# A change to a kernel

A Trainium2 kernel in raw Bass. Each change is traced through the code before it is run; then its result is given, and at the end why.

## The inputs

From the reference program:

~~~python
D_MODEL = 1024
BATCH = 1
SEQ = 256
DEPTH = 2
HEAD_DIM = 64
N_HEADS_GDN = 6
N_HEADS_DSW = 6
N_HEADS_SB = 4
D_GDN = N_HEADS_GDN * HEAD_DIM
D_DSW = N_HEADS_DSW * HEAD_DIM
D_SB = N_HEADS_SB * HEAD_DIM
D_MIX = D_GDN + D_DSW + D_SB
CONV_WIDTH = 4
GDN_CHUNK = 64
DSW_CONFIGS = ((128, 1), (512, 4), (2048, 16))
SB_BLOCK = 128
D_FF = 2816
N_EXPERTS = 8
TOP_K = 2
MOE_D_FF = 3584
PLE_DIM = 256
N_DENSE = (DEPTH + 1) // 2
N_MOE = DEPTH // 2
RMS_EPS = 1e-6
IN_SPLITS = (D_GDN,) * 4 + (N_HEADS_GDN,) * 2 + (D_DSW,) * 3 + (D_SB,) * 3
D_IN = 4 * D_GDN + 2 * N_HEADS_GDN + 3 * D_DSW + 3 * D_SB
kernel_name = 'hybrid_gdn_dilated_stickbreaking_moe'
F32 = jnp.float32
_drawn_inputs = setup_inputs
def setup_inputs(seed: int = 0) -> dict:
    key = jax.random.key(seed)
    ks = jax.random.split(key, 24)
    def nrm(k, shape, scale):
        return scale * jax.random.normal(k, shape, F32)
    dt = jnp.exp(jax.random.uniform(ks[6], (DEPTH, N_HEADS_GDN), F32, math.log(1e-3), math.log(1e-1)))
    return {
        'x': nrm(ks[0], (BATCH, SEQ, D_MODEL), 1.0),
        'p': nrm(ks[1], (DEPTH, BATCH, SEQ, PLE_DIM), 1.0),
        'attn_norm_w': 1.0 + nrm(ks[2], (DEPTH, D_MODEL), 0.02),
        'w_in': nrm(ks[3], (DEPTH, D_MODEL, D_IN), D_MODEL ** -0.5),
        'conv_w': nrm(ks[4], (DEPTH, CONV_WIDTH, 3 * D_GDN), CONV_WIDTH ** -0.5),
        'a_log': jnp.log(jax.random.uniform(ks[5], (DEPTH, N_HEADS_GDN), F32, 1.0, 16.0)),
        'dt_bias': dt + jnp.log(-jnp.expm1(-dt)),
        'gdn_norm_w': 1.0 + nrm(ks[7], (DEPTH, HEAD_DIM), 0.02),
        'dsw_norm_w': 1.0 + nrm(ks[8], (DEPTH, HEAD_DIM), 0.02),
        'sb_norm_w': 1.0 + nrm(ks[9], (DEPTH, HEAD_DIM), 0.02),
        'w_out': nrm(ks[10], (DEPTH, D_MIX, D_MODEL), D_MIX ** -0.5),
        'ffn_norm_w': 1.0 + nrm(ks[11], (DEPTH, D_MODEL), 0.02),
        'ffn_w1': nrm(ks[12], (N_DENSE, D_MODEL, D_FF), D_MODEL ** -0.5),
        'ffn_w3': nrm(ks[13], (N_DENSE, D_MODEL, D_FF), D_MODEL ** -0.5),
        'ffn_w2': nrm(ks[14], (N_DENSE, D_FF, D_MODEL), D_FF ** -0.5),
        'router_w': nrm(ks[15], (N_MOE, D_MODEL, N_EXPERTS), D_MODEL ** -0.5),
        'moe_w1': nrm(ks[16], (N_MOE, N_EXPERTS, D_MODEL, MOE_D_FF), D_MODEL ** -0.5),
        'moe_w3': nrm(ks[17], (N_MOE, N_EXPERTS, D_MODEL, MOE_D_FF), D_MODEL ** -0.5),
        'moe_w2': nrm(ks[18], (N_MOE, N_EXPERTS, MOE_D_FF, D_MODEL), MOE_D_FF ** -0.5),
        'ple_proj': nrm(ks[19], (DEPTH, PLE_DIM, D_MODEL), PLE_DIM ** -0.5),
        'ple_norm_w': 1.0 + nrm(ks[20], (DEPTH, D_MODEL), 0.02),
        'ple_gate': nrm(ks[21], (DEPTH, D_MODEL, D_MODEL), D_MODEL ** -0.5),
        'final_norm_w': 1.0 + nrm(ks[22], (D_MODEL,), 0.02),
    }
def setup_inputs(seed=0):
    import zlib
    import numpy as np
    out = dict(_drawn_inputs(seed))
    spreads = {}
    factors = {'gdn_norm_w': 18.714,
     'dsw_norm_w': 8.245,
     'sb_norm_w': 9.881,
     'ple_norm_w': 200.0,
     'final_norm_w': 22.621,
     'ffn_norm_w': 4.719}
    for name, (base, spread) in spreads.items():
        noise = np.random.default_rng([zlib.crc32(name.encode()), seed]).standard_normal(out[name].shape)
        drawn = base * np.exp(spread * noise) if base else spread * noise
        out[name] = jnp.asarray(drawn.astype(out[name].dtype))
    for name, factor in factors.items():
        out[name] = (out[name] * factor).astype(out[name].dtype)
    return out
~~~

## The kernel

This version passes the check below. Parts that the changes do not touch are left out, as marked.

~~~python
from contextlib import ExitStack
import numpy as np
import concourse.bass as bass
from concourse import mybir
ALU = mybir.AluOpType
ACT = mybir.ActivationFunctionType
F32 = mybir.dt.float32
F32R = mybir.dt.float32r
I32 = mybir.dt.int32
AX_X = mybir.AxisListType.X
P = 128
T, D = 256, 1024
NB = T // P
# ... lines 14 to 21 left out
NE, TOPK, MFF = 8, 2, 3584
NJ = MFF // 512
# ... lines 24 to 29 left out
MORE = T * TOPK // (P + 1)
NI = NE + MORE + 1
# ... lines 32 to 36 left out
HEAD_PARTS = ((DG, HW, 0), (0, HG, NB * HW), (DG + DW, HS, NB * (HW + HG)))
OUT_CHUNKS = (3, 4, 5, 0, 1, 2, 6, 7)
NLEV = 7
# ... lines 40 to 43 left out
        self.sem, self.k = sem, 0
    def up(self):
        self.k += 1
        return 1
# ... lines 48 to 50 left out
class Tiles:
    def __init__(self):
        self.at, self.filled, self.drained, self.last, self.phase = {}, 0, {"v": 0, "a": 0}, {}, "before"
    def add(self, key, bank, who):
        self.filled += 1
        for w in who:
            self.drained[w] += 1
        before = self.last.get(bank)
        self.at[key] = dict(bank=bank, filled=self.filled, before=before, phase=self.phase,
                            back=int(self.phase == "after" and before["phase"] == "round"),
                            drained={w: self.drained[w] for w in who})
        self.last[bank] = self.at[key]
    def drain(self, key, who):
        for w in who:
            self.drained[w] += 1
        self.at[key]["drained"] = {w: self.drained[w] for w in who}
# ... lines 67 to 83 left out
    def add(key, who):
        t.add(key, n[0] % 8, who)
        n[0] += 1
# ... lines 87 to 107 left out
    for kind in ("KK", "QK"):
# ... lines 109 to 124 left out
    for key, who in (("W0", "v"), ("CS", "v"), ("S", "a"), ("CS", "v"), ("KS0", "v"), ("KS1", "v"), ("CS", "v"),
                     ("QS0", "a"), ("QS1", "a"), ("CS", "v"), ("W1", "v"), ("O0", "a"), ("O1", "v")):
# ... lines 127 to 137 left out
def ple_tiles(t, L):
# ... lines 139 to 142 left out
    for m in range(2):
        for b in range(NB):
            t.drain(("PP", L, b, m), "v")
# ... lines 146 to 148 left out
def gather_tiles(t, when):
    t.add(("GA", when, 0), 2, "av")
    t.add(("GA", when, 1), 3, "av")
def round_tiles(t, last):
    ph = "last" if last else "each"
# ... lines 154 to 161 stand in the diff
        t.add(("A", ph, 0), 0, "a")
    for m in range(2):
# ... lines 164 to 173 stand in the diff
    norm_tiles(t, 1)
    for f in range(NF):
        t.add(("H", f), f % 4, "av")
# ... lines 177 to 181 left out
    norm_tiles(t, 4)
    t.add(("LG",), 4, "a")
    t.add(("LT",), 6, "v")
# ... lines 185 to 191 stand in the diff
    round_tiles(t, False)
    per_fill = t.filled - t.base_filled
    per_drain = {w: t.drained[w] - t.base[w] for w in "va"}
    for tile in t.at.values():
        if tile["phase"] == "round" and tile["before"]["phase"] == "before":
            tile["before"], tile["back"] = t.last[tile["bank"]], 1
    t.filled, t.drained, t.phase = t.base_filled, dict(t.base), "after"
# ... lines 199 to 201 left out
def plan_loads(tiles):
    order, until, turn = [], {}, {}
    early = [0]
    def add(key, tile, signal=False, behind=None):
        order.append(key)
        if signal:
            early[0] += 1
            until[key] = ("signal", early[0])
        else:
            until[key] = ("tile", tile)
        turn[key] = tiles.at[behind or tile]["filled"]
# ... lines 213 to 230 left out
    def group(ph, j, kinds="AB"):
        for kind in kinds:
# ... lines 233 to 247 left out
    before, signals = len(order), early[0]
    rest_of_item("each")
    each = order[before:]
# ... lines 251 to 254 left out
    last = len(order) - before
    ple_loads(add, 1)
    after = order[before:]
    return dict(before=order[:before], each=each, after=after, last=last, until=until, turn=turn,
                per_signal=per_signal)
def expert_place(key):
    kind, _, j, half = key
# ... lines 262 to 267 left out
        add(("PG", L, m, 1), ("PG", L, 1, m))
CONSTS = {}
# ... lines 270 to 276 stand in the diff
def shape_constants():
    c = np.zeros((P, NCONST), np.float32)
    i = np.arange(P)
    def put(name, value):
        a, w = CONSTS[name]
        c[:, a:a + w] = np.asarray(value, np.float32).reshape(-1, w)
# ... lines 283 to 287 left out
    put("slots", np.tile(i, (P, 1)))
# ... lines 289 to 297 left out
    put("mult", m)
    b = i[:, None] < i[None, :]
    put("earlier", np.concatenate([b, np.ones((P, P)), b], 1))
    put("lower8", np.tile((np.arange(NE)[None, :] < np.arange(NE)[:, None]).reshape(1, -1), (P, 1)))
# ... lines 302 to 307 stand in the diff
COL_ROUTER = COL_CONV + DEPTH * CQ * CONV
NCOL = COL_ROUTER + KC * NE
# ... lines 310 to 312 left out
def build(nc, x, stream, experts, columns, rows, final_w, consts, out):
# ... lines 314 to 316 left out
    in_round, after = plan["before"] + plan["each"], plan["before"] + plan["after"]
# ... lines 318 to 321 left out
    with ExitStack() as ctx:
        def sb(name, shape, dt=F32):
            return ctx.enter_context(nc.sbuf_tensor(name, shape, dt))
        def sem(name):
            return ctx.enter_context(nc.semaphore(name))
# ... lines 327 to 335 left out
        hn = sb("hn", [P, NB, D])
        with nc.sbuf_tensor("attn", [P, 2 * KC * T], F32) as attn:
            pass
        xh = sb("xh", [P, KC * T], F32R)
        xl = sb("xl", [P, KC * T], F32R)
        gh = sb("gh", [P, 2, T], F32R)
# ... lines 342 to 347 stand in the diff
        off, place = 0, {}
        for k, w in sizes.items():
            place[k] = (off, w)
            off += w
        work = sb("work", [P, off])
# ... lines 353 to 355 left out
        def cc(name, start=0, width=None):
            a, w = CONSTS[name]
            return cst[:, a + start:a + start + (w - start if width is None else width)]
        def col(n):
            return cols[:, n:n + 1]
        ident, ones = cc("ident"), cc("ones")
# ... lines 362 to 371 left out
        dec, mt, xt, xi = area("dec"), area("mt"), area("xt"), area("xi")
# ... lines 373 to 383 left out
        def part(start, width):
            return work[:, start:start + width]
# ... lines 386 to 392 left out
        pick = part(4096, 256).rearrange("p (b s) -> p b s", b=NB)
        pickg = part(4352, 256).rearrange("p (b s) -> p b s", b=NB)
        back = part(4608, 256)
        logits = part(4608, 256)[0:NE]
        ysb = part(4864, 1024)
        R0 = 5888
# ... lines 399 to 402 left out
        oidx = part(R0 + 28, 8)
        rank = part(R0 + 36, 16).rearrange("p (b e) -> p b e", b=NB)
        sel = part(R0 + 52, 16).rearrange("p (b e) -> p b e", b=NB)
        gate = part(R0 + 68, 16).rearrange("p (b e) -> p b e", b=NB)
        exl = part(R0 + 84, 16).rearrange("p (b e) -> p b e", b=NB)
        cum = part(R0 + 100, 24)
        pos1 = part(R0 + 124, 16).rearrange("p (b e) -> p b e", b=NB)
        tabf = part(R0 + 140, 8)
# ... lines 411 to 419 stand in the diff
        s_in, s_small, s_cst = sem("x_landed"), sem("small_inputs_landed"), sem("constants_landed")
        s_fw = sem("final_weight_landed")
        s_land = [sem(f"weights_landed_{i}") for i in range(RING)]
        s_fill = sem("psum_filled")
        s_used = sem("weights_used_within_a_tile")
        s_hi, s_lo = sem("weights_upper_part_ready"), sem("weights_split")
        s_free = {"v": sem("psum_drained_by_vector"), "a": sem("psum_drained_by_scalar")}
        s_out = sem("output_written")
        s_vstep, s_astep, s_pstep = sem("vector_step"), sem("scalar_step"), sem("gpsimd_step")
        s_sumsq, s_rstd = sem("row_squares_summed"), sem("row_rstd_ready")
        s_hn = {"v": sem("hn_block1_ready"), "a": sem("hn_block0_ready")}
# ... lines 431 to 441 left out
        s_ple = sem("ple_added")
        s_ffg = sem("dense_product_split")
# ... lines 444 to 449 stand in the diff
        def through(count, it, per):
            return count if it is None else it * per + count
        def filled(eng, key, it=None, back=0):
            eng.wait_ge(s_fill, through(tiles.at[key]["filled"] - back * per_fill, it, per_fill))
        def drained(eng, key, who, it=None, back=0):
            eng.wait_ge(s_free[who], through(tiles.at[key]["drained"][who] - back * per_drain[who], it, per_drain[who]))
# ... lines 456 to 465 left out
                now = tiles.at[key]["filled"]
# ... lines 467 to 470 left out
        def split_upper(n, it):
            nc.scalar.wait_ge(s_land[n % RING], through(16 * (n // RING + 1), it, 16 * laps))
            nc.scalar.copy(whi[:, n % RING, :], raw[:, n % RING, :]).then_inc(s_hi, 1)
        def split_lower(n, it):
            nc.vector.wait_ge(s_hi, through(n + 1, it, per_load))
            nc.vector.tensor_tensor(wlo[:, n % RING, :], raw[:, n % RING, :], whi[:, n % RING, :].bitcast(F32),
                                    ALU.subtract).then_inc(s_lo, 1)
        def ready(eng, key, it=None):
            eng.wait_ge(s_lo, through(load_at[key] + 1, it, per_load))
# ... lines 480 to 489 left out
        def _(sp):
# ... lines 491 to 494 left out
            def load(src, order, n, it=None):
                if n >= RING:
# ... lines 497 to 499 left out
                    else:
                        sp.wait_ge(s_used, through(what, it, per_signal))
# ... lines 502 to 516 left out
            sp.wait_ge(s_tab, 1)
# ... lines 518 to 535 left out
        def _(pool):
# ... lines 537 to 552 left out
            def mixers(L):
# ... lines 554 to 561 left out
                for lev in range(NLEV):
                    if lev == NLEV - 1:
                        head_rstd(L, 0)
                    for g in range(GS):
# ... lines 566 to 572 left out
                        m = cc("levels", lev * P, P).unsqueeze(1).broadcast_to([P, 3, P])
                        nc.gpsimd.tensor_tensor(cm[:, GW * g:GW * g + GW].rearrange("p (s i) -> p s i", s=3),
                                                mt[:, GW * g:GW * g + GW].rearrange("p (s i) -> p s i", s=3),
# ... lines 576 to 588 stand in the diff
            if occ in (1, 4):
                drained(eng, ("WO", occ // 3, b, 1), "v")
# ... lines 591 to 597 stand in the diff
        def _(act):
            st = Count(s_astep)
            split = Split(split_upper)
            def norm(occ, items=None):
# ... lines 602 to 612 left out
                nc.scalar.activation(hn[:, 0, :], h[:, 0, :], ACT.Copy,
                                     scale=area("rstd", 0, 1)).then_inc(s_hn["a"], 1)
# ... lines 615 to 634 left out
            def mixers(L):
# ... lines 636 to 721 left out
                nc.scalar.copy(s1, bank(("S", L), 0, 192)).then_inc(s_free["a"], 1)
# ... lines 723 to 733 left out
                nc.scalar.copy(o[:, 0, 0:DG], bank(("O0", L), 0, DG)).then_inc(s_free["a"], 1)
# ... lines 735 to 737 left out
                for c in range(4):
                    filled(act, ("OT", L, c))
                    nc.scalar.copy(xh[:, 512 * c:512 * c + 512], bank(("OT", L, c))).then_inc(s_free["a"], 1)
# ... lines 741 to 762 left out
            nc.scalar.copy(rh, cols[:, COL_ROUTER:NCOL]).then_inc(s_router, 1)
# ... lines 764 to 769 left out
            nc.scalar.copy(logits, bank(("LG",), 0, T)[0:NE]).then_inc(s_free["a"], 1)
# ... lines 771 to 773 left out
            def gathered(when, it):
                if when == "each":
                    filled(act, ("B", when, NJ - 1), it)
                for half in range(2):
                    filled(act, ("GA", when, half), it)
                    for q in range(4):
                        k = 4 * half + q
# ... lines 781 to 789 stand in the diff
                nc.scalar.activation(ms[j % 2], bank(key), ACT.Silu).then_inc(s_free["a"], 1)
            def turned(ph, j, it):
                filled(act, ("TT", ph, j), it)
                nc.scalar.copy(mTh[j % 2], bank(("TT", ph, j))).then_inc(s_free["a"], 1)
            def rest_of_item(ph, it):
                for j in range(1, NJ):
                    if j > 2:
                        drained(act, ("B", ph, j - 2), "v", it)
                    elif j == 2:
                        drained(act, ("B", "each", 0), "v", it, 1)
# ... lines 800 to 802 left out
                    if j < NJ - 1:
                        split.behind(("B", ph, j), it)
# ... lines 805 to 810 stand in the diff
                    drained(act, ("B", ph, NJ - 1), "v", it)
                    silu(ph, 0, it)
# ... lines 813 to 829 stand in the diff
            items = act.value_load(table[0:1, MORE + 3:MORE + 4], min_val=NE - 1, max_val=NE - 1 + MORE)
            split.in_round()
            with act.Fori(0, items) as i:
                rest_of_item("each", i)
# ... lines 834 to 839 left out
        def _(dve):
            st = Count(s_vstep)
            split = Split(split_lower)
            def step():
                dve.wait_ge(st.sem, st.n)
            def norm(occ, items=None):
                dve.wait_ge(s_rstd, occ + 1)
                nc.vector.tensor_scalar(hn[:, 1, :], h[:, 1, :], area("rstd", 1, 1), None, ALU.mult).then_inc(s_hn["v"], 1)
# ... lines 848 to 856 left out
            def lower_part(key, hi, lo, it=None):
                drained(dve, key, "a", it)
                nc.vector.tensor_tensor(lo, bank(key), hi.bitcast(F32), ALU.subtract).then_inc(s_free["v"], 1)
# ... lines 860 to 886 left out
            def decays(L):
# ... lines 888 to 891 left out
                nc.vector.tensor_tensor(area("gx", 6, 6), area("gc", 12, 6), area("gc", 0, 6),
                                        ALU.subtract).then_inc(st.sem, st.up())
# ... lines 894 to 930 left out
            def delta(L):
# ... lines 932 to 979 left out
                        nc.vector.tensor_tensor(prob[:, k, :], prob[:, k, :], cc("mult"), ALU.mult).then_inc(s_dpr, 1)
# ... lines 981 to 1002 left out
                for lev in range(1, NLEV):
                    for g in range(GS):
                        at = slice(GW * g, GW * g + GW)
                        last = lev == NLEV - 1
# ... lines 1007 to 1060 left out
            def head_columns(n):
                first, count, _ = HEAD_PARTS[n]
# ... lines 1063 to 1090 left out
            def add_to_residual(key, b, m, it=None):
                filled(dve, key, it)
                v = h[:, b, 512 * m:512 * m + 512]
                nc.vector.tensor_tensor(v, v, bank(key), ALU.add).then_inc(s_free["v"], 1)
# ... lines 1095 to 1111 left out
                            ins = nc.vector.tensor_copy(att[:, c - CQ, :], bank(("I", L, t), T * (c % 2), T))
# ... lines 1113 to 1149 left out
            for f in range(NF):
# ... lines 1151 to 1157 left out
                nc.vector.tensor_tensor(gl[:, f % 2, :], ffp[f % 2], gh[:, f % 2, :].bitcast(F32),
                                        ALU.subtract).then_inc(s_ffg, 1)
# ... lines 1160 to 1165 left out
            nc.vector.tensor_tensor(rl, cols[:, COL_ROUTER:NCOL], rh.bitcast(F32), ALU.subtract).then_inc(s_router, 1)
            split.behind(("Y2", 1, 1))
            ple(0)
# ... lines 1169 to 1181 stand in the diff
            nc.vector.tensor_reduce(top, lg, AX_X, ALU.max).then_inc(st.sem, st.up())
            other = [lg[:, b, :].unsqueeze(1).broadcast_to([P, NE, NE]) for b in range(NB)]
            own = [lg[:, b, :].unsqueeze(2).broadcast_to([P, NE, NE]) for b in range(NB)]
            lower8 = cc("lower8").rearrange("p (e f) -> p e f", e=NE)
            for b in range(NB):
                nc.vector.tensor_tensor(pairs[0][:, b], other[b], own[b], ALU.is_gt).then_inc(st.sem, st.up())
# ... lines 1188 to 1191 left out
            nc.vector.tensor_tensor(exl, lg, top.unsqueeze(2).broadcast_to([P, NB, NE]), ALU.subtract).then_inc(s_lsub, 1)
# ... lines 1193 to 1196 left out
            nc.vector.tensor_reduce(rank, pairs[0], AX_X, ALU.add).then_inc(st.sem, st.up())
            step()
            nc.vector.tensor_scalar(sel, rank, TOPK - 0.5, None, ALU.is_lt).then_inc(s_sel, 1)
            dve.wait_ge(s_sel, 1)
            dve.wait_ge(s_lex, 1)
            nc.vector.tensor_tensor(exl, exl, sel, ALU.mult).then_inc(st.sem, st.up())
            step()
            nc.vector.tensor_reduce(den, exl, AX_X, ALU.add).then_inc(st.sem, st.up())
# ... lines 1205 to 1212 left out
            nc.vector.tensor_tensor(pos1, cum[:, 0:16].rearrange("p (b e) -> p b e", b=NB), sel,
                                    ALU.mult).then_inc(st.sem, st.up())
            step()
# ... lines 1216 to 1222 stand in the diff
                                    ALU.mult).then_inc(st.sem, st.up())
            step()
            nc.vector.tensor_reduce(oidx, pairs[0][:, 0], AX_X, ALU.add).then_inc(st.sem, st.up())
            step()
            shape = [P, MORE + 1, NE]
            nc.vector.tensor_tensor(osel, oidx.unsqueeze(1).broadcast_to(shape), cc("item").unsqueeze(2).broadcast_to(shape),
                                    ALU.is_equal).then_inc(st.sem, st.up())
            step()
            nc.vector.tensor_tensor(osel, osel, over.unsqueeze(1).broadcast_to(shape), ALU.mult).then_inc(st.sem, st.up())
# ... lines 1232 to 1237 left out
            nc.vector.tensor_tensor(oprd[:, 4], osel, cc("expert").unsqueeze(1).broadcast_to(shape),
                                    ALU.mult).then_inc(st.sem, st.up())
            nc.vector.tensor_reduce(tabf[:, MORE + 2:MORE + 3], over, AX_X, ALU.add).then_inc(st.sem, st.up())
            step()
            nc.vector.tensor_reduce(posi[:, :, NE:NI], oprd[:, 0:2], AX_X, ALU.add).then_inc(st.sem, st.up())
            nc.vector.tensor_reduce(gati[:, :, NE:NI], oprd[:, 2:4], AX_X, ALU.add).then_inc(st.sem, st.up())
            nc.vector.tensor_reduce(tabf[:, 1:MORE + 2], oprd[:, 4], AX_X, ALU.add).then_inc(st.sem, st.up())
            nc.vector.tensor_scalar(tabf[:, 0:1], tabf[:, MORE + 2:MORE + 3], 0.0, NE - 1.0, ALU.mult,
                                    ALU.add).then_inc(st.sem, st.up())
            nc.vector.tensor_scalar(tabf[:, MORE + 3:MORE + 4], tabf[:, MORE + 2:MORE + 3], NE - 1.0, None,
                                    ALU.add).then_inc(st.sem, st.up())
            step()
            nc.vector.tensor_scalar(posi[:, :, NE:NI], posi[:, :, NE:NI], -1.0 - P, None,
# ... lines 1251 to 1256 stand in the diff
                    for q in range(4):
                        k = 4 * half + q
                        ins = nc.vector.scalar_tensor_tensor(out=xl[:, P * k:P * k + P], in0=bank(("GA", when, half), P * q, P),
# ... lines 1260 to 1269 left out
            def rest_of_item(ph, it):
                for j in range(1, NJ):
                    turned(ph, j - 1, it)
                    split.behind(("A", ph, j), it)
# ... lines 1274 to 1279 stand in the diff
                turned(ph, NJ - 1, it)
                if ph == "each":
                    split.behind(("B", ph, NJ - 1), it)
                    split.behind(("A", ph, 0), it)
                    split.behind(("YY", ph, 1), it)
# ... lines 1285 to 1295 stand in the diff
            product("first", 0, None)
            split.behind(("B", "first", 0))
            dve.wait_ge(s_tab, 1)
# ... lines 1299 to 1308 stand in the diff
            dve.wait_ge(s_rstd, 7)
            dve.wait_ge(s_fw, 16)
# ... lines 1311 to 1314 left out
        def _(pe):
            def opened(key, it=None):
                before = tiles.at[key]["before"]
                if before is None:
                    return
                back = tiles.at[key]["back"]
                for who, count in before["drained"].items():
                    pe.wait_ge(s_free[who], through(count - back * per_drain[who], it, per_drain[who]))
            def norm(occ, items=None):
                for c in range(4):
                    opened(("T", occ, c), items)
                    if c == 0:
                        pe.wait_ge(s_hn["a"], occ + 1)
                        pe.wait_ge(s_hn["v"], occ + 1)
# ... lines 1329 to 1331 left out
                    ins.then_inc(s_fill, 1)
# ... lines 1333 to 1342 left out
            def both_blocks(keys, name, width, items=None, turned=None):
                for half in range(2):
                    ready(pe, name + (half,), items)
                    for b, key in enumerate(keys):
# ... lines 1347 to 1354 left out
                        if half:
                            ins.then_inc(s_fill, 1)
# ... lines 1357 to 1508 left out
                         lambda k: ps[lanes(k), tiles.at[("S", L)]["bank"], HD * (k // 2):HD * (k // 2) + HD])
# ... lines 1510 to 1559 left out
            def ple(L, items=None):
                ready(pe, ("PP", L), items)
                for m in range(2):
                    for b in range(NB):
# ... lines 1564 to 1568 left out
                        ins.then_inc(s_fill, 1)
# ... lines 1570 to 1576 left out
            def dense_down(f):
                pe.wait_ge(s_ffg, f + 1)
                ready(pe, ("w2", f // 2))
                for m in range(2):
                    for b in range(NB):
# ... lines 1582 to 1585 left out
                        if f == NF - 1:
                            ins.then_inc(s_fill, 1)
                if f % 2 and f < NF - 1:
                    ins.then_inc(s_used, 1)
            for f in range(NF):
# ... lines 1591 to 1597 left out
                ins.then_inc(s_fill, 1)
# ... lines 1599 to 1610 left out
            ins.then_inc(s_fill, 1)
# ... lines 1612 to 1615 left out
            ins.then_inc(s_fill, 1)
            opened(("POS",))
            pe.wait_ge(s_sel, 1)
            pe.matmul(bank(("POS",), 0, NE), cc("upto"), sel[:, 0, :], start=True, stop=True)
            for start in (NE, 2 * NE):
                pe.matmul(bank(("POS",), start, NE), ones, sel[:, 0, :], start=True, stop=False)
# ... lines 1622 to 1642 stand in the diff
                opened(key, it)
                for half in range(2):
                    ready(pe, key + (half,), it)
                    for q in range(4):
                        k = 4 * half + q
                        ins = product(bank(key), x_part(P * k, P), weights(key + (half,), 512 * q, 512), k == 0, k == KC - 1)
                    ins.then_inc(s_fill if half else s_used, 1)
            def turn(ph, j, it):
# ... lines 1651 to 1653 left out
                ins.then_inc(s_fill, 1)
            def down(ph, j, it):
# ... lines 1656 to 1659 left out
                for half in range(2):
                    ready(pe, ("C", ph, j, half), it)
                    for m in range(2):
# ... lines 1663 to 1667 left out
                        if j == NJ - 1 and half:
                            ins.then_inc(s_fill, 1)
                    if j < NJ - 1 or half == 0:
                        ins.then_inc(s_used, 1)
            def rest_of_item(ph, it):
                for j in range(1, NJ):
                    up("A", ph, j, it)
                    if j == 1:
                        drained(pe, ("B", "each", 0), "v", it, 1)
# ... lines 1677 to 1684 stand in the diff
                turn(ph, NJ - 1, it)
                if ph == "each":
                    drained(pe, ("GA", ph, 1), "v", it)
                    up("A", ph, 0, it)
# ... lines 1689 to 1707 stand in the diff
            pe.wait_ge(s_tab, 1)
            items = pe.value_load(table[0:1, MORE + 3:MORE + 4], min_val=NE - 1, max_val=NE - 1 + MORE)
            with pe.Fori(0, items) as i:
# ... lines 1711 to 1735 left out
        kind = key[0]
# ... lines 1737 to 1744 left out
        if kind in ("WO", "PG"):
# ... lines 1746 to 1760 left out
    for key in plan["each"]:
        n, (kind, _, j, half) = expert_place(key), key
# ... lines 1763 to 1788 left out
~~~

## The check

Each version is built for the chip and then run in the instruction-level simulator with its race detector on. The run must end, and the outputs must be finite and agree with the reference within bounds. A version can fail by a data race, a semaphore race, a deadlock, NaN or inf, wrong values, a read of memory that it has not written, or a refusal by the build. The simulator fills memory that was never written with NaN and refuses most reads of bytes that still belong to an earlier tile.

## Change 1, to the kernel above

~~~diff
--- before.py
+++ after.py
@@ -154,8 +154,11 @@
     for j in range(1, NJ):
         t.add(("A", ph, j), 2 * (j % 2), "a")
         t.add(("TT", ph, j - 1), 6 + (j - 1) % 2, "av")
-        if j == NJ - 1 and not last:
-            gather_tiles(t, ph)
+        if j == NJ - 1:
+            if last:
+                t.add(("GT",), 2, "a")
+            else:
+                gather_tiles(t, ph)
         t.add(("B", ph, j), 2 * (j % 2) + 1, "v")
     t.add(("TT", ph, NJ - 1), 6 + (NJ - 1) % 2, "av")
     if not last:
@@ -164,10 +167,9 @@
         t.add(("YY", ph, m), 4 + m, "a")
     if not last:
         t.add(("B", ph, 0), 1, "v")
-    for m, b, bank in ((0, 0, 2), (0, 1, 6), (1, 0, 7), (1, 1, 3)):
-        t.add(("SC", ph, b, m), bank, "v")
-    if not last:
-        t.add(("GT", ph), 0, "a")
+    if last:
+        for m, b, bank in ((0, 0, 2), (0, 1, 6), (1, 0, 7), (1, 1, 3)):
+            t.add(("SC", b, m), bank, "v")
 def plan_tiles():
     t = Tiles()
     mixer_tiles(t, 0)
@@ -185,7 +187,6 @@
     t.add(("POS",), 5, "v")
     gather_tiles(t, "first")
     t.add(("A", "first", 0), 0, "a")
-    t.add(("GT", "first"), 6, "a")
     t.add(("B", "first", 0), 1, "v")
     t.base_filled, t.base = t.filled, dict(t.drained)
     t.phase = "round"
@@ -270,7 +271,7 @@
 _at = 0
 for _name, _w in (("ident", P), ("ones", P), ("upto", P), ("from", P), ("headsum", P), ("slots", P),
                   ("levels", NLEV * P), ("dist", 384), ("mult", 384), ("earlier", 384), ("lower8", NE * NE),
-                  ("expert", NE), ("item", MORE + 1), ("eps", 1)):
+                  ("expert", NE), ("item", MORE + 1), ("eps", 1), ("token", NB)):
     CONSTS[_name] = (_at, _w)
     _at += _w
 NCONST = _at
@@ -302,6 +303,7 @@
     put("expert", np.tile(np.arange(NE), (P, 1)))
     put("item", np.tile(np.arange(MORE + 1), (P, 1)))
     put("eps", np.full((P, 1), EPS))
+    put("token", i[:, None] + P * np.arange(NB)[None, :])
     return c
 COL_NORM = lambda occ: occ * KC
 COL_CONV = 3 * DEPTH * KC
@@ -342,6 +344,14 @@
         gl = sb("gl", [P, 2, T], F32R)
         rh, rl = gh[:, 0, 0:KC * NE], gl[:, 0, 0:KC * NE]
         table = sb("table", [1, 8], I32)
+        token = sb("token", [P, NB], I32)
+        to_slot = sb("to_slot", [P, NB * TOPK], I32)
+        to_y = sb("to_y", [P, NB * TOPK], I32)
+        slot_token = sb("slot_token", [P, NI], I32)
+        now_token = sb("now_token", [P, 1], I32)
+        x_rows = nc.dram_tensor("x_rows", (T, D), F32, kind="Internal").ap()
+        y_rows = nc.dram_tensor("y_rows", (1 + NI * P, D), F32, kind="Internal").ap()
+        slots_dram = nc.dram_tensor("slots_dram", (P * NI, 1), I32, kind="Internal").ap()
         sizes = dict(xc=CQ * (T + 3) + 1, qkv=CQ * T, att=CA * T, z=NB * DG, dva=NB * HW * (HD + 1), sva=NB * DS,
                      dec=1536, mt=1536, xt=1536, xi=1536, ab=24, em=30, lnp=12, beta=12, g=12, gc=18, xa=12,
                      e1=24, gx=12, eg=12, ss=64, rs=68, rstd=2, nm=12, rden=12)
@@ -411,9 +421,24 @@
         posi = part(R0 + 148, NB * NI).rearrange("p (b i) -> p b i", b=NB)
         gati = part(R0 + 148 + NB * NI, NB * NI).rearrange("p (b i) -> p b i", b=NB)
         pairs = [part(R0 + 200 + 128 * i, 128).rearrange("p (b e f) -> p b e f", b=NB, e=NE) for i in range(2)]
-        osel = part(R0 + 456, (MORE + 1) * NE).rearrange("p (r e) -> p r e", e=NE)
-        oprd = part(R0 + 456 + 32, 5 * (MORE + 1) * NE).rearrange("p (a r e) -> p a r e", a=5, e=NE)
-        assert R0 + 456 + 192 <= place["z"][0]
+        osel = part(R0 + 460, (MORE + 1) * NE).rearrange("p (r e) -> p r e", e=NE)
+        oprd = part(R0 + 460 + 32, 5 * (MORE + 1) * NE).rearrange("p (a r e) -> p a r e", a=5, e=NE)
+        ranked = part(R0 + 460 + 192, TOPK * 16).rearrange("p (k b e) -> p k b e", k=TOPK, b=NB)
+        item_of = part(R0 + 460 + 224, 16).rearrange("p (b e) -> p b e", b=NB)
+        past = part(R0 + 460 + 240, 16).rearrange("p (b e) -> p b e", b=NB)
+        moved = part(R0 + 460 + 256, NE)
+        chosen = part(R0 + 460 + 264, 6 * 16).rearrange("p (a k b e) -> p a k b e", a=3, k=TOPK, b=NB)
+        of_rank = part(R0 + 460 + 360, 12).rearrange("p (a k b) -> p a k b", a=3, k=TOPK)
+        slot_row = part(R0 + 460 + 372, 4)
+        y_row = part(R0 + 460 + 376, 4)
+        y_kept = part(R0 + 460 + 380, 4)
+        y_limit = part(R0 + 460 + 384, 1)
+        assert R0 + 460 + 385 <= place["z"][0]
+        rest = part(place["xt"][0], 3 * D)
+        yg = [rest[:, D * i:D * i + D] for i in range(3)] + [part(place["z"][0], D)]
+        xg = hn[:, 0, :]
+        nil = part(place["z"][0], D)
+        row_gate = part(R0 + 200 + 256, NB * TOPK)
         f0 = place["dec"][0]
         finw = part(f0, D)
         res = part(f0 + D, NB * D).rearrange("p (b c) -> p b c", b=NB)
@@ -444,6 +469,10 @@
         s_router = sem("router_weights_split")
         s_lsub, s_lex = sem("router_logits_shifted"), sem("router_exponentials_ready")
         s_sel, s_tab, s_pick = sem("experts_selected"), sem("item_table_ready"), sem("item_selection_ready")
+        s_nil, s_zero = sem("zeros_ready"), sem("tables_zeroed")
+        s_xrow, s_rows, s_slot = sem("normalised_rows_written"), sem("row_numbers_ready"), sem("slots_written")
+        s_stok, s_now = sem("slot_tokens_landed"), sem("item_tokens_ready")
+        s_xg, s_yw, s_yg = sem("item_rows_landed"), sem("item_results_written"), sem("earlier_results_landed")
         s_res = sem("result_ready")
         def bank(key, start=0, width=512):
             return ps[:, tiles.at[key]["bank"], start:start + width]
@@ -576,13 +605,60 @@
                                                 m, ALU.mult).then_inc(s_cm, 1)
                 head_rstd(L, 1)
                 head_rstd(L, 2)
+            def zeros():
+                nc.gpsimd.memset(slot_token[:, :], 0).then_inc(s_nil, 1)
+                nc.gpsimd.memset(nil, 0.0).then_inc(s_nil, 1)
+                pool.wait_ge(s_nil, 2)
+                pool.dma_start(slots_dram.rearrange("(p i) c -> p (i c)", p=P), slot_token[:, :]).then_inc(s_zero, 16)
+                pool.dma_start(y_rows[0:1, :], nil[0:1, :]).then_inc(s_yw, 16)
+                pool.wait_ge(s_zero, 16)
+                pool.wait_ge(s_yw, 16)
+            def slots():
+                pool.wait_ge(s_rows, 2)
+                for b in range(NB):
+                    for k in range(TOPK):
+                        n = NB * k + b
+                        pool.indirect_dma_start(slots_dram, bass.IndirectOffsetOnAxis(ap=to_slot[:, n:n + 1], axis=0),
+                                                token[:, b:b + 1], None).then_inc(s_slot, 16)
+                pool.wait_ge(s_slot, 16 * NB * TOPK)
+                pool.dma_start(slot_token[:, :], slots_dram.rearrange("(p i) c -> p (i c)", p=P)).then_inc(s_stok, 16)
+                pool.wait_ge(s_stok, 16)
+            def item_rows(it):
+                filled(pool, ("GA", "each", 1), it, 1)
+                nc.gpsimd.tensor_copy(now_token[:, :], slot_token[:, bass.ds(it + 1, 1)]).then_inc(s_now, 1)
+                pool.wait_ge(s_now, it + 1)
+                y_at = pool.snap(it * P + 1)
+                pool.indirect_dma_start(xg, None, x_rows, bass.IndirectOffsetOnAxis(ap=now_token[:, 0:1], axis=0)).then_inc(
+                    s_xg, 16)
+                return y_at
+            def item_results(it, y_at):
+                drained(pool, ("YY", "each", 1), "a", it)
+                pool.dma_start(y_rows[bass.ds(y_at, P), :], ysb).then_inc(s_yw, 16)
+                pool.wait_ge(s_yw, it * 16 + 32)
+            def earlier_results():
+                for n in range(NB * TOPK):
+                    pool.indirect_dma_start(yg[n], None, y_rows,
+                                            bass.IndirectOffsetOnAxis(ap=to_y[:, n:n + 1], axis=0)).then_inc(s_yg, 16)
             nc.gpsimd.memset(area("rs", 32, 32), -0.5).then_inc(st.sem, st.up())
             pool.wait_ge(st.sem, st.n)
+            zeros()
             mixers(0)
             rstd(1)
             rstd(2)
             mixers(1)
             rstd(4)
+            for who in "av":
+                pool.wait_ge(s_hn[who], 5)
+            pool.dma_start(x_rows.rearrange("(b p) c -> p b c", p=P), hn[:, :, :]).then_inc(s_xrow, 16)
+            slots()
+            pool.wait_ge(s_xrow, 16)
+            filled(pool, ("GA", "first", 1))
+            pool.wait_ge(s_tab, 1)
+            items = pool.value_load(table[0:1, MORE + 3:MORE + 4], min_val=NE - 1, max_val=NE - 1 + MORE)
+            with pool.Fori(0, items) as i:
+                y_at = item_rows(i)
+                item_results(i, y_at)
+            earlier_results()
             rstd(5)
             rstd(6)
         def residual_ready(eng, occ, b, items):
@@ -591,7 +667,7 @@
             elif occ == 2:
                 drained(eng, ("Y2", b, 1), "v")
             elif occ == 5:
-                drained(eng, ("SC", "last", b, 1), "v", items)
+                drained(eng, ("SC", b, 1), "v", items)
             elif occ in (3, 6):
                 eng.wait_ge(s_ple, 4 * (occ // 3) - 1 + b)
         @block.scalar
@@ -781,9 +857,9 @@
                         ins = nc.scalar.activation(xh[:, P * k:P * k + P], bank(("GA", when, half), P * q, P), ACT.Copy,
                                                    scale=col(COL_NORM(4) + k))
                     ins.then_inc(s_free["a"], 1)
-            def scatter_matrix(when, it):
-                filled(act, ("GT", when), it)
-                nc.scalar.copy(back, bank(("GT", when), 0, T)).then_inc(s_free["a"], 1)
+            def scatter_matrix(it):
+                filled(act, ("GT",), it)
+                nc.scalar.copy(back, bank(("GT",), 0, T)).then_inc(s_free["a"], 1)
             def silu(ph, j, it):
                 key = ("A", ph, j)
                 filled(act, key, it)
@@ -805,6 +881,8 @@
                 if ph == "each":
                     gathered(ph, it)
                     split.behind(("B", ph, NJ - 1), it, most=2)
+                else:
+                    scatter_matrix(it)
                 turned(ph, NJ - 1, it)
                 if ph == "each":
                     split.behind(("B", ph, NJ - 1), it)
@@ -813,17 +891,16 @@
                     split.behind(("A", ph, 0), it)
                 else:
                     split.behind(("B", ph, NJ - 1), it)
+                act.wait_ge(s_yw, through(16, it, 16))
                 for m in range(2):
                     filled(act, ("YY", ph, m), it)
                     nc.scalar.copy(ysb[:, 512 * m:512 * m + 512], bank(("YY", ph, m))).then_inc(s_free["a"], 1)
                 if ph == "each":
                     split.behind(("YY", ph, 1), it)
-                    scatter_matrix(ph, it)
                     split.behind(("B", ph, 0), it)
             gathered("first", None)
             silu("first", 0, None)
             split.behind(("A", "first", 0))
-            scatter_matrix("first", None)
             split.behind(("B", "first", 0))
             drained(act, ("B", "first", 0), "v")
             act.wait_ge(s_tab, 1)
@@ -1169,13 +1246,53 @@
             mixers(1)
             norm(4)
             split.behind(("WO", 1, 1, 1))
-            def selection(i):
+            def first_selection():
                 for b in range(NB):
-                    p = posi[:, b, bass.ds(i, 1)] if not isinstance(i, int) else posi[:, b, i:i + 1]
-                    g = gati[:, b, bass.ds(i, 1)] if not isinstance(i, int) else gati[:, b, i:i + 1]
-                    nc.vector.tensor_scalar(pick[:, b, :], cc("slots"), p, None, ALU.is_equal)
-                    ins = nc.vector.tensor_scalar(pickg[:, b, :], cc("slots"), p, g, ALU.is_equal, ALU.mult)
+                    ins = nc.vector.tensor_scalar(pick[:, b, :], cc("slots"), posi[:, b, 0:1], None, ALU.is_equal)
                 ins.then_inc(s_pick, 1)
+            def last_selection(i):
+                for b in range(NB):
+                    ins = nc.vector.tensor_scalar(pickg[:, b, :], cc("slots"), posi[:, b, bass.ds(i, 1)],
+                                                  gati[:, b, bass.ds(i, 1)], ALU.is_equal, ALU.mult)
+                ins.then_inc(s_pick, 1)
+            def row_numbers():
+                nc.vector.tensor_copy(token[:, :], cc("token")).then_inc(st.sem, st.up())
+                nc.vector.tensor_scalar(ranked[:, 0], rank, 0.5, None, ALU.is_lt).then_inc(st.sem, st.up())
+                nc.vector.tensor_scalar(past, pos1, P + 0.5, None, ALU.is_gt).then_inc(st.sem, st.up())
+                nc.vector.scalar_tensor_tensor(out=moved, in0=oidx, scalar=float(NE), in1=cc("expert"), op0=ALU.add,
+                                               op1=ALU.subtract).then_inc(st.sem, st.up())
+                step()
+                nc.vector.tensor_tensor(ranked[:, 1], sel, ranked[:, 0], ALU.subtract).then_inc(st.sem, st.up())
+                nc.vector.tensor_tensor(item_of, past, moved.unsqueeze(1).broadcast_to([P, NB, NE]),
+                                        ALU.mult).then_inc(st.sem, st.up())
+                nc.vector.scalar_tensor_tensor(out=past, in0=past, scalar=-float(P), in1=pos1, op0=ALU.mult,
+                                               op1=ALU.add).then_inc(st.sem, st.up())
+                step()
+                nc.vector.tensor_tensor(item_of, item_of, cc("expert").unsqueeze(1).broadcast_to([P, NB, NE]),
+                                        ALU.add).then_inc(st.sem, st.up())
+                step()
+                for k in range(TOPK):
+                    nc.vector.tensor_tensor(chosen[:, 0, k], ranked[:, k], item_of, ALU.mult).then_inc(st.sem, st.up())
+                    nc.vector.tensor_tensor(chosen[:, 1, k], ranked[:, k], past, ALU.mult).then_inc(st.sem, st.up())
+                    nc.vector.tensor_tensor(chosen[:, 2, k], ranked[:, k], gate, ALU.mult).then_inc(st.sem, st.up())
+                step()
+                for a in range(3):
+                    nc.vector.tensor_reduce(of_rank[:, a], chosen[:, a], AX_X, ALU.add).then_inc(st.sem, st.up())
+                nc.vector.tensor_scalar(y_limit, tabf[:, MORE + 3:MORE + 4], -0.5, None, ALU.add).then_inc(st.sem, st.up())
+                step()
+                item, place_in, g = (of_rank[:, a].rearrange("p k b -> p (k b)") for a in range(3))
+                nc.vector.tensor_copy(row_gate, g).then_inc(st.sem, st.up())
+                nc.vector.scalar_tensor_tensor(out=slot_row, in0=place_in, scalar=float(NI), in1=item, op0=ALU.mult,
+                                               op1=ALU.add).then_inc(st.sem, st.up())
+                nc.vector.scalar_tensor_tensor(out=y_row, in0=item, scalar=float(P), in1=place_in, op0=ALU.mult,
+                                               op1=ALU.add).then_inc(st.sem, st.up())
+                nc.vector.tensor_scalar(y_kept, item, y_limit, None, ALU.is_lt).then_inc(st.sem, st.up())
+                step()
+                nc.vector.tensor_scalar(slot_row, slot_row, -float(NI), None, ALU.add).then_inc(st.sem, st.up())
+                nc.vector.tensor_tensor(y_row, y_row, y_kept, ALU.mult).then_inc(st.sem, st.up())
+                step()
+                nc.vector.tensor_copy(to_slot[:, :], slot_row).then_inc(s_rows, 1)
+                nc.vector.tensor_copy(to_y[:, :], y_row).then_inc(s_rows, 1)
             filled(dve, ("LT",))
             nc.vector.tensor_copy(lg, bank(("LT",), 0, 16).rearrange("p (b e) -> p b e", b=NB)).then_inc(s_free["v"], 1)
             drained(dve, ("LT",), "v")
@@ -1216,7 +1333,7 @@
             nc.vector.tensor_scalar(posi[:, :, 0:NE], pos1, -1.0, None, ALU.add).then_inc(st.sem, st.up())
             nc.vector.tensor_copy(gati[:, :, 0:NE], gate).then_inc(st.sem, st.up())
             step()
-            selection(0)
+            first_selection()
             nc.vector.tensor_scalar(over, cum[:, 16:24], P + 0.5, None, ALU.is_gt).then_inc(st.sem, st.up())
             step()
             nc.vector.tensor_tensor(pairs[0][:, 0], over.unsqueeze(1).broadcast_to([P, NE, NE]), lower8,
@@ -1251,6 +1368,12 @@
                                     ALU.add).then_inc(st.sem, st.up())
             nc.vector.tensor_copy(table[0:1, 0:MORE + 4], tabf[0:1, 0:MORE + 4]).then_inc(s_tab, 1)
             step()
+            row_numbers()
+            def earlier_result(n):
+                dve.wait_ge(s_yg, 16 * (n + 1))
+                v = h[:, n % NB, :]
+                nc.vector.scalar_tensor_tensor(out=v, in0=yg[n], scalar=row_gate[:, n:n + 1], in1=v, op0=ALU.mult,
+                                               op1=ALU.add).then_inc(st.sem, st.up())
             def gathered(when, it):
                 for half in range(2):
                     drained(dve, ("GA", when, half), "a", it)
@@ -1274,6 +1397,10 @@
                     product(ph, j, it)
                     if j < NJ - 1:
                         split.behind(("B", ph, j), it)
+                    if ph == "last" and 2 <= j < 2 + NB * TOPK:
+                        if j == 4:
+                            step()
+                        earlier_result(j - 2)
                 if ph == "each":
                     gathered(ph, it)
                     split.behind(("B", ph, NJ - 1), it, most=2)
@@ -1285,11 +1412,13 @@
                     product(ph, 0, it)
                 else:
                     split.behind(("B", ph, NJ - 1), it)
-                for m in range(2):
-                    for b in range(NB):
-                        add_to_residual(("SC", ph, b, m), b, m, it)
                 if ph == "each":
                     split.behind(("B", ph, 0), it)
+                else:
+                    step()
+                    for m in range(2):
+                        for b in range(NB):
+                            add_to_residual(("SC", b, m), b, m, it)
             gathered("first", None)
             split.behind(("LG",))
             split.behind(("A", "first", 0))
@@ -1299,10 +1428,9 @@
             items = dve.value_load(table[0:1, MORE + 3:MORE + 4], min_val=NE - 1, max_val=NE - 1 + MORE)
             split.in_round()
             with dve.Fori(0, items) as i:
-                filled(dve, ("GT", "each"), i, 1)
-                selection(i + 1)
                 rest_of_item("each", i)
             split.after()
+            last_selection(items)
             rest_of_item("last", items)
             norm(5, items)
             ple(1, items)
@@ -1622,21 +1750,31 @@
                 ins = pe.matmul(bank(("POS",), start, NE), cc("upto") if start == NE else ones, sel[:, 1, :], start=False,
                                 stop=True)
             ins.then_inc(s_fill, 1)
-            def gather(when, it, number):
-                pe.wait_ge(s_pick, number)
+            def first_gather():
+                pe.wait_ge(s_pick, 1)
                 for half in range(2):
-                    key = ("GA", when, half)
-                    opened(key, it)
+                    key = ("GA", "first", half)
+                    opened(key)
                     for q in range(4):
                         k = 4 * half + q
                         for b in range(NB):
                             ins = pe.matmul(bank(key, P * q, P), hn[:, b, P * k:P * k + P], pick[:, b, :], start=(b == 0),
                                             stop=(b == NB - 1))
                     ins.then_inc(s_fill, 1)
-            def scatter_matrix(when, it):
-                opened(("GT", when), it)
+            def gather(it):
+                pe.wait_ge(s_xg, through(16, it, 16))
+                for half in range(2):
+                    key = ("GA", "each", half)
+                    opened(key, it)
+                    for q in range(4):
+                        k = 4 * half + q
+                        ins = pe.transpose(bank(key, P * q, P), xg[:, P * k:P * k + P], ident)
+                    ins.then_inc(s_fill, 1)
+            def scatter_matrix(it):
+                pe.wait_ge(s_pick, 2)
+                opened(("GT",), it)
                 for b in range(NB):
-                    ins = pe.transpose(bank(("GT", when), P * b, P), pickg[:, b, :], ident)
+                    ins = pe.transpose(bank(("GT",), P * b, P), pickg[:, b, :], ident)
                 ins.then_inc(s_fill, 1)
             def up(kind, ph, j, it):
                 key = (kind, ph, j)
@@ -1677,8 +1815,11 @@
                     else:
                         drained(pe, ("B", ph, j - 1), "v", it)
                     turn(ph, j - 1, it)
-                    if j == NJ - 1 and ph == "each":
-                        gather(ph, it, it + 2)
+                    if j == NJ - 1:
+                        if ph == "each":
+                            gather(it)
+                        else:
+                            scatter_matrix(it)
                     up("B", ph, j, it)
                     down(ph, j - 1, it)
                 drained(pe, ("B", ph, NJ - 1), "v", it)
@@ -1689,19 +1830,17 @@
                 down(ph, NJ - 1, it)
                 if ph == "each":
                     up("B", ph, 0, it)
-                drained(pe, ("GT", "each"), "a", it, 1)
+                    return
+                drained(pe, ("GT",), "a", it)
                 for m in range(2):
                     drained(pe, ("YY", ph, m), "a", it)
                     for b in range(NB):
-                        opened(("SC", ph, b, m), it)
-                        pe.matmul(bank(("SC", ph, b, m)), back[:, P * b:P * b + P], ysb[:, 512 * m:512 * m + 512], start=True,
+                        opened(("SC", b, m), it)
+                        pe.matmul(bank(("SC", b, m)), back[:, P * b:P * b + P], ysb[:, 512 * m:512 * m + 512], start=True,
                                   stop=True).then_inc(s_fill, 1)
-                if ph == "each":
-                    scatter_matrix(ph, it)
-            gather("first", None, 1)
+            first_gather()
             drained(pe, ("GA", "first", 1), "v")
             up("A", "first", 0, None)
-            scatter_matrix("first", None)
             up("B", "first", 0, None)
             for who in "va":
                 pe.wait_ge(s_free[who], tiles.base[who])
~~~

### Trace

1. Hunks in order.
- `round_tiles`: `("GT",)` goes to bank 2 in the last item only, and `("SC", b, m)` exists only there.
- `plan_tiles`: `("GT", "first")` in bank 6 is gone.
- Constants: `token` is added, with its `put`.
- Buffers: int32 `token`, `to_slot`, `to_y`, `slot_token`, `now_token`; DRAM `x_rows`, `y_rows`, `slots_dram`.
- Work area: `osel` moves to R0+460, new areas follow, and `yg`, `xg`, `nil`, `row_gate` alias old ones.
- Ten semaphores are new.
- GpSimd: zeroing, slot scatter, per-item row gather and result store, four final gathers.
- ScalarE: one `scatter_matrix`, and a wait on `s_yw`.
- VectorE: split selections, `row_numbers`, `earlier_result`.
- TensorE: `first_gather`, a transposing `gather`, and scatter only in the last item.

2. Do the PSUM tiles still follow TensorE's order? At j=6 the plan adds A (bank 0), TT5 (bank 7), GT (bank 2), B (bank 1). TensorE runs `up("A")`, `turn`, `scatter_matrix(it)`, `up("B")`. GT follows A5 in bank 2, and `opened(("GT",), it)` waits for A5's drain. SC(0,0) in bank 2 waits for GT's drain; banks 6, 7 and 3 hold TT6, TT5 and B5 before. The orders agree, and `opened` covers each reuse.

3. Removing GT-first leaves LT before TT0 in bank 6. The plan rewires that predecessor to the previous round. At it=0 the loop's entry is covered by `pe.wait_ge(s_free[who], tiles.base[who])`. ScalarE's GT drain sits after its j loop, before `turned(ph, NJ - 1)`, which matches the plan if the left-out lines 800 to 802 keep silu and turn in order.

4. Work offsets relative to R0: pairs end at 456, `row_gate` is 456..460, `osel` 460..492, `oprd` 492..652, `ranked` 652..684, `item_of` 684..700, `past` 700..716, `moved` 716..724, `chosen` 724..820, `of_rank` 820..832, `slot_row` 832, `y_row` 836, `y_kept` 840, `y_limit` 844. They are disjoint. The end, 5888+845=6733, is guarded by the assert. `rest` takes 3072 columns, equal to xt plus xi (1536 each). `finw` and `res` take 3072 from `dec`, equal to dec plus mt, so they end where `rest` begins.

5. `nil` takes 1024 columns from z, but z has 2*384=768. The other 256 fall in `dva`. Could this destroy something? The memset is early, and `pool.wait_ge(s_nil, 2)` and `pool.wait_ge(s_yw, 16)` precede `mixers(0)` on that engine. The writer of dva's extra column is left out, so its order with this memset is not visible.

6. Row arithmetic: MORE = 512//129 = 3 and NI = 12. For expert 5, position 130, `oidx`=1: past=1, moved=1+8-5=4, item=4+5=9, place=130-128=2. `slot_row` = 2*12+9-12 = 21, which is partition 1, column 9 of `slot_token`. `y_row` = 9*128+2 = 1154. The item's store begins at 9*128+1 = 1153, and place 2 is its second row. The values agree.

7. Which rows are kept? `items` = 7 + overflows, so with one overflow it is 8 and the last item is 8. `y_limit` = 7.5; item 8 gives 0 and reads zero row 0, and items 0..7 read stored rows. The last item arrives through GT and SC. Each contribution counts once.

8. Vector chain: `item_of` reads `past` and the next instruction rewrites it with no step between. That is write after read on one engine; the stale case the Trainium skill's VectorE page measures is read after write, so the page does not settle this pair. The reads of `item_of`, `past` and `ranked` as new values follow a `step()`. `to_slot` and `to_y` each increment `s_rows`, and GpSimd waits for 2.

9. Token rows: `hn[:, b]` goes to DRAM row p+128b, and `token` holds i+128b. The store waits for both `s_hn` at 5, the occurrence-4 norm. Before `xg` overwrites hn block 0, GpSimd has waited for `s_xrow` 16 and `filled(pool, ("GA", "first", 1))`, so both earlier readers are done.

10. Loop, it=0: `now_token` takes column 1, the gather raises `s_xg` to 16, and TensorE waits for 16. ScalarE waits for `s_yw` 16, met by the zero row, then fills `ysb`. GpSimd waits for YY, stores, and waits for 32. it=1: `filled(pool, ("GA", "each", 1), 1, 1)` is round 0's transpose, so `xg` is free; ScalarE's wait is 32. A middle trip it=4: `s_xg` 80, ScalarE's wait 80, GpSimd's wait 96. The last item with items=8 needs `s_yw` 144, and trip 7 waits for 7*16+32=144. Every DMA on `s_xg` and `s_yw` completes before the next is issued, so these counts are sound, and no cycle of waits shows.

11. Slot scatter: four indirect DMAs share `s_slot`, but the only wait is for 64, the full sum. Destination rows are distinct. The zeroing DMA has landed before. Whether the detector compares the four at row or tensor grain is not shown.

12. Final gathers: `earlier_results` loops n=0..3, each issue with `.then_inc(s_yg, 16)`, with no wait between them. VectorE runs `dve.wait_ge(s_yg, 16 * (n + 1))`, that is 16 at j=2, 32 at j=3, 48 at j=4 and 64 at j=5. Does 16 mean `yg[0]` has landed? The Trainium skill's "DMA: Bandwidth & Descriptors" says SWDGE makes 16 engines each post +1 independently, and that two DMAs in flight on one semaphore let the later one's early completions fill the earlier one's count.

13. By numbers: DMA 0 may have 15 increments and DMA 1 one, giving 16 with a share of `yg[0]` missing. The wait is then met by different increments, and `in0=yg[n]` may read bytes still being written. Is there another order? The `step()` at j=4 covers VectorE's own writes to `h`, and the A, TT and B waits do not involve this DMA queue. Only n=3's wait at 64 is a full total. Waits 16, 32 and 48 are unsound on every run, since all four gathers are issued back to back.

14. Remaining places: `last_selection` reads `posi` at `items`, at most 10 of 12, and raises `s_pick` to 2, which TensorE awaits. The updates of `h` at n=2,3 follow a step, and SC additions follow another. The new operands keep GpSimd off PSUM, and the transposes are fp32 into PSUM.

15. Weighing: arithmetic, banks and the loop's handshakes hold. The fault found is `s_yg`: partial waits on one semaphore shared by four gathers in flight. A detector that tracks which increments meet a wait reports it at VectorE's first wait for 16, before the data race behind it. The doubt is whether it treats one GpSimd queue as completing in order; the unseen dva writer is a smaller doubt. The forecast is a semaphore race.

Verdict before the run: it fails with a semaphore race (chance of passing: 36 in 100).

### Result

The version failed with a data race.

~~~text
RaceCondition: Single-core race (core 0)
WRITE(work) without proper synchronization with prior op READ(work) that updates item_results_written to 16, but this WRITE only waited on item_results_written >= 0. The prior op is SDMA packets on SWDGE queue 0 (qPoolDynamic) engines 0,1,2,3,4,5,6,7,8,9,10,11,12,13,14,15 (#1 on engine 0).
Prior Instruction I-1521 :  PL DMACopy out=[dt.float32@y_rows_set:[[64, 16], [1, 1], [1, 64]]] in=[dt.float32@work_set+7196:[[15726, 1], [64, 16], [1, 64]]] queue=qPoolDynamic mode=Copy oob_is_err=True cce_op=AluOpType.bypass single_packet=False ant_dge_precooked=False  update:S[item_results_written]+=16
Current Instruction I-3096 : DVE Memset wait:S[small_inputs_landed]>=48 out=[dt.float32@work_set+8028:[[15726, 128], [65, 12]]] mode=Const constant=1065353216  update:S[vector_step]++1
~~~

## Trying a fix

The message pairs the DMA that reads `nil` for row 0 of `y_rows` (from `work` column 7196, raising `item_results_written` to 16) with a VectorE memset of 1.0 at column 8028, step 65, which waits only for `small_inputs_landed` 48. `nil` takes D = 1024 columns at z, 7196 to 8219. But z has 768, so dva starts at 7964, and its ones columns 8028, 8093 and 8158 lie inside `nil`. Step 5 saw the overlap and left it open. GpSimd's memset could also erase those ones. The repair can supply zeros outside `work`: `slot_token` already holds 128 x 12 zero words, and 128 x 8 of them fill the row without new space. `yg[3]` covers the same columns, but only after the mixers. Separately, the partial `s_yg` waits of steps 12 and 13 are replaced by the full total, 64.

~~~diff
--- before.py
+++ after.py
@@ -438,5 +438,4 @@
         yg = [rest[:, D * i:D * i + D] for i in range(3)] + [part(place["z"][0], D)]
         xg = hn[:, 0, :]
-        nil = part(place["z"][0], D)
         row_gate = part(R0 + 200 + 256, NB * TOPK)
         f0 = place["dec"][0]
@@ -608,8 +607,8 @@
             def zeros():
                 nc.gpsimd.memset(slot_token[:, :], 0).then_inc(s_nil, 1)
-                nc.gpsimd.memset(nil, 0.0).then_inc(s_nil, 1)
-                pool.wait_ge(s_nil, 2)
+                pool.wait_ge(s_nil, 1)
                 pool.dma_start(slots_dram.rearrange("(p i) c -> p (i c)", p=P), slot_token[:, :]).then_inc(s_zero, 16)
-                pool.dma_start(y_rows[0:1, :], nil[0:1, :]).then_inc(s_yw, 16)
+                pool.dma_start(y_rows[0:1, :].rearrange("r (p c) -> (r p) c", p=P),
+                               slot_token[:, 0:D // P].bitcast(F32)).then_inc(s_yw, 16)
                 pool.wait_ge(s_zero, 16)
                 pool.wait_ge(s_yw, 16)
@@ -1371,5 +1370,5 @@
             row_numbers()
             def earlier_result(n):
-                dve.wait_ge(s_yg, 16 * (n + 1))
+                dve.wait_ge(s_yg, 16 * NB * TOPK)
                 v = h[:, n % NB, :]
                 nc.vector.scalar_tensor_tensor(out=v, in0=yg[n], scalar=row_gate[:, n:n + 1], in1=v, op0=ALU.mult,
~~~

Neither zero source nor GpSimd memset touches `work` any longer, so the reported pair is gone. Integer zero has the bits of 0.0, and both DMAs only read `slot_token`, which is reloaded after their waits. All four final gathers can finish without VectorE, so waiting for 64 adds no cycle. The risks are the reshaped one-row view, the bitcast of an int32 slice, and a later race in reused work areas or the indirect transfers. Chance of passing: 66 in 100.

The patched version passed the check.

The pass confirms that the reported overlap is gone, with the patched version not run on a chip. The patch cures the fault. The `s_yg` hunk was not tested alone. It gives up an overlap: `earlier_result(0)` now waits for all four gathers, where one semaphore per gather would keep it. The forecast's claim that no GpSimd memset touches `work` is false: `nc.gpsimd.memset(area("rs", 32, 32), -0.5)` still does.

## Why change 1 failed

The rule comes from the message and from the Trainium skill's overview: engines run independently unless a semaphore joins them. The `s_nil` and `s_yw` waits in `zeros()` stop GpSimd alone. Before the change there was no zero row and no DMA read of z and `dva` at the start, so VectorE's fill of the ones needed no such wait.

A chip could be harmed (not run). Row 0, read for contributions that are not kept, could carry 1.0 in columns 832, 897 and 962. GpSimd's memset of `nil` covers all 128 partitions, so if it came after VectorE's fill it would leave 0.0 in the first three ones columns of `dva`.

The trace in hindsight. Step 5 reached the place and then let it go. It asked whether the spill could destroy something, and answered with waits that "precede `mixers(0)` on that engine". An order on GpSimd alone does not hold back VectorE. The step rightly noted that the writer of `dva`'s extra column is left out and its order not visible, but it left that open instead of looking for a semaphore that could give the order.

The printed code was enough for strong suspicion: `s_nil` is waited for only inside `zeros()`, the only other waits on `s_yw` are ScalarE's in the items and GpSimd's own, and the change gives VectorE no wait on either. `HD + 1` in the size also hints at an extra column filled apart from the data.

Step 15 called this "a smaller doubt" and ranked `s_yg` first, although `zeros()` runs at the start and the four gathers at the end.

The partial waits in steps 12 and 13 are a real fault by the Trainium skill's DMA page: a later gather's increments are ordered neither after the wait nor after the increments that it counts. No run shows it, since the first stopped earlier and the patched version waits for the full 64. The other counts hold on recount, among them 845 columns, 144 and row 1154.

To carry over. When a change borrows part of a work area as scratch, compare its width with the area's size. For every neighbour it spills into, look for a wait, direct or through a chain of waits, that orders the scratch user, its DMAs included, against that neighbour's readers and writers on other engines.
